# A change to a kernel

A Trainium2 kernel in raw Bass. Each change is traced through the code before it is run; then its result is given, and at the end why.

## The inputs

From the reference program:

~~~python
D_MODEL = 1024
BATCH = 1
SEQ = 1024
DEPTH = 2
CTX_LEN = 256
GRID_W = 64
MIX_W = D_MODEL
FOURIER_W = MIX_W // 4
FOURIER_GROUPS = 4
FOURIER_GD = FOURIER_W // FOURIER_GROUPS
POOL_W = MIX_W // 4
POOL_WINDOWS = (2, 4, 8, 16)
POOL_GD = POOL_W // len(POOL_WINDOWS)
ATTN_W = MIX_W - FOURIER_W - POOL_W
QK_DIM = 64
V_DIM = 2 * QK_DIM
N_HEADS = ATTN_W // V_DIM
QK_W = N_HEADS * 2 * QK_DIM
Q_BLOCK = 128
ROPE_THETA = 10000.0
EPS = 1e-6
A_OFF = 0
B_OFF = A_OFF + FOURIER_W
Q_OFF = B_OFF + POOL_W
K_OFF = Q_OFF + QK_W
V_OFF = K_OFF + QK_W
G_OFF = V_OFF + ATTN_W
IN_W = G_OFF + MIX_W
DEPTH_2 = 1
CHUNK = 64
SUB = 16
N_SUB = CHUNK // SUB
A_HEADS = 8
A_DK = 128
A_KEY = A_HEADS * A_DK
A_DV = D_MODEL // A_HEADS
B_HEADS = 4
B_KEY = D_MODEL // 2
B_DK = B_KEY // B_HEADS
B_DV = D_MODEL // B_HEADS
B_RANK = 16
B_GATE_NORM = 16.0
C_HEADS = 8
C_DK = 128
C_KEY = C_HEADS * C_DK
C_DV = D_MODEL // C_HEADS
C_CONV = 4
C_QKV = 2 * C_KEY + D_MODEL
D_FF = 4 * D_MODEL
def setup_inputs(seed=0):
    out = dict(first_inputs(seed))
    for name, value in second_inputs(seed + 1).items():
        if name != "x":
            out[name + "_2"] = value
    return out
def setup_inputs(seed=0):
    import zlib
    import numpy as np
    out = dict(_drawn_inputs(seed))
    spreads = {}
    factors = {'qk_norm_g': 8.0, 'lam_vecs': 2.81, 'subln_g': 3.789}
    for name, (base, spread) in spreads.items():
        noise = np.random.default_rng([zlib.crc32(name.encode()), seed]).standard_normal(out[name].shape)
        drawn = base * np.exp(spread * noise) if base else spread * noise
        out[name] = jnp.asarray(drawn.astype(out[name].dtype))
    for name, factor in factors.items():
        out[name] = (out[name] * factor).astype(out[name].dtype)
    return out
~~~

## The kernel

This version passes the check below. Parts that the changes do not touch are left out, as marked.

~~~python
from contextlib import ExitStack, contextmanager
import math
import concourse.bass as bass
import concourse.mybir as mybir
F32 = mybir.dt.float32
F32R = mybir.dt.float32r
ALU = mybir.AluOpType
ACT = mybir.ActivationFunctionType
AX = mybir.AxisListType
P = 128
D = 1024
KD = D // P
SEQ, CTX = 1024, 256
NT, NTC = SEQ // P, CTX // P
NTA = NT + NTC
DEPTH = 2
EPS = 1e-6
CH = 512
FW = 256
HEADS, QK, DV = 4, 64, 128
# ... lines 21 to 26 left out
NCK = SEQ // CK
# ... lines 28 to 41 left out
    before = nc.snapshot_sems()
# ... lines 43 to 45 left out
def modulations(C):
    nc, ins = C.nc, C.ins
    NCH = 3 * D // CH
# ... lines 49 to 56 stand in the diff
        w = sb("w", [P, NB, KD, CH])
        bm = sb("bm", [2, DEPTH, 3 * D])
        mrow = sb("mrow", [2, DEPTH, 3 * D])
        ng = sb("ng", [P, DEPTH, KD])
        lv = sb("lv", [P, DEPTH, 4, QK])
        lp = sb("lp", [P, DEPTH, 2, QK])
        ls = sb("ls", [P, DEPTH, 4])
        cr = sb("cr", [4 * 24, P])
        ps = st.enter_context(nc.psum_tensor("m_ps", [P, NB, CH], F32))
        psT = st.enter_context(nc.psum_tensor("m_psT", [P, DEPTH, 16, 2], F32))
        psC = st.enter_context(nc.psum_tensor("m_psC", [P, 4 * 24], F32))
# ... lines 68 to 83 left out
        block = st.enter_context(nc.Block())
        chunk = lambda n: (n // NCH, slice(n % NCH * CH, (n % NCH + 1) * CH))
        @block.sync
        def _(sp):
# ... lines 88 to 100 left out
            for l in range(DEPTH):
                for r in range(2):
                    sp.dma_start(bm[r:r + 1, l, :], ins["b_mod"][l:l + 1, :]).then_inc(s_b, 16)
            with nc.allow_non_contiguous_dma("4 KB of channel vectors each"):
                for l in range(DEPTH):
                    sp.dma_start(ng[:, l, :], ins["norm_g"][l].rearrange("(k p) -> p k", p=P)).then_inc(s_b, 16)
# ... lines 107 to 112 stand in the diff
            sp.dma_start(cr[:], ins["gdn_conv_2"][0].rearrange("j (s p) -> (j s) p", p=P)).then_inc(s_cr, 16)
            for n in range(NB, NCH + NB):
# ... lines 115 to 125 left out
            sp.wait_ge(s_gd, 16 * DEPTH)
# ... lines 127 to 142 left out
        def _(pe):
# ... lines 144 to 151 left out
            for m in range(0, N, 2):
# ... lines 153 to 156 left out
                for k in range(KD):
                    for n in (m, m + 1):
                        half = slice(HALF * (n % 2), HALF * (n % 2 + 1))
# ... lines 160 to 167 left out
        def _(dve):
# ... lines 169 to 177 left out
            def lam_sums():
                dve.wait_ge(s_lv, 16 * DEPTH)
# ... lines 180 to 184 left out
            def lams():
                dve.wait_ge(s_le, 1)
                for l in range(DEPTH):
                    dve.tensor_tensor(C.neglams[l][:], ls[:, l, 3:4], ls[:, l, 2:3], ALU.subtract)
                dve.drain()
                for l in range(DEPTH):
                    lam_init = 0.8 - 0.6 * math.exp(-0.3 * l)
                    dve.tensor_scalar(C.neglams[l][:], C.neglams[l][:], lam_init, None, ALU.subtract)
            dve.wait_ge(s_b, 16 * 3 * DEPTH)
# ... lines 194 to 203 left out
def norm_project(C, tag, x_in, norms, segs, gains=(), next_loads=None):
    nc, ins = C.nc, C.ins
    NB = 8
    SG = 4
    KH = KD // 2
    with ExitStack() as st:
        sb = lambda n, s, dt=F32: st.enter_context(nc.sbuf_tensor(f"{tag}_{n}", s, dt))
        sem = lambda n: nc.alloc_semaphore(f"{tag}_{n}")
        raw = sb("raw", [P, 2, KH, CH])
        wh = sb("wh", [P, 2, KH, CH], F32R)
# ... lines 214 to 221 stand in the diff
        full = sb("full", [P, 2, KD, P])
        ps = st.enter_context(nc.psum_tensor(f"{tag}_ps", [P, NB, CH], F32))
# ... lines 224 to 232 left out
        s_xl = [sem(f"x_loaded{b}") for b in range(XB)]
# ... lines 234 to 244 left out
        block = st.enter_context(nc.Block())
        normed = [(t, r) for t0, m, r in norms for t in range(t0, t0 + m)]
        NN = len(normed)
        part = lambda ap, half, t: ap[:, half * KH:(half + 1) * KH, t * P:(t + 1) * P]
        plan, n0, c0 = [], 0, 0
        for s in segs:
            chunks = s["w"].shape[1] // CH
            per = len(s["tiles"]) if s["kind"] == "token" else 2 * (CH // P)
# ... lines 253 to 263 left out
        def _(pe):
            def product(s, kh, j, u):
                for k in range(KH):
                    kk = kh * KH + k
                    for q, (first, second) in enumerate(((0, 0), (0, 1), (1, 0))):
                        h, w = (C.hi, C.lo)[first], (wh, wl)[second]
                        if s["kind"] == "token":
                            t = s["tiles"][j]
                            lhsT, rhs = h[:, kk, t * P:(t + 1) * P], w[:, kh, k, :]
                        else:
                            cc, half = j // 2, j % 2
# ... lines 275 to 327 left out
        def split_and_take(eng, split, take, units, boundary):
            for q, s in enumerate(plan):
                boundary(q, s)
                def step(i, b, more):
                    c = s["c0"] + s["group"] * i + b
                    if more:
                        eng.wait_ge(s_half, c + 1)
                        split(0, c + 1)
                    for j in units(s):
                        take(s, i, b * s["per"] + j)
                    if more:
                        eng.wait_ge(s_mm, s["n0"] + s["per"] * (s["group"] * i + b + 1))
                        split(1, c + 1)
# ... lines 341 to 353 left out
        def _(act):
            act.sem_inc(s_eA, NB // 2)
            def split(kh, c):
                act.wait_ge(s_raw[kh], 16 * (c + 1))
                act.copy(wh[:, kh], raw[:, kh]).then_inc(s_wh[kh], 1)
# ... lines 359 to 361 left out
            def boundary(q, s):
# ... lines 363 to 369 stand in the diff
                t, r = normed[i]
# ... lines 371 to 378 left out
                act.copy(part(C.hi, 0, t), full[:, i % 2, 0:KH]).then_inc(s_hA, 1)
# ... lines 380 to 389 stand in the diff
        @block.gpsimd
        def _(pool):
# ... lines 392 to 394 left out
            def rest(i):
                t = normed[i][0]
# ... lines 397 to 418 left out
        def _(dve):
            dve.sem_inc(s_eD, NB // 2)
            def split(kh, c):
                dve.wait_ge(s_wh[kh], c + 1)
                dve.tensor_tensor(wl[:, kh], raw[:, kh], wh[:, kh], ALU.subtract).then_inc(s_wl[kh], 1)
# ... lines 424 to 426 left out
            def scaled(i):
# ... lines 428 to 430 left out
                dve.tensor_scalar(xs[:, i % 2, :], xt[:, i % XB, :], rs[:, i:i + 1], None, ALU.mult).then_inc(s_xs, 1)
            def shape(i):
                t, r = normed[i]
# ... lines 434 to 445 left out
            for i in range(NN):
                shape(i)
                if i == 0:
                    for kh in range(2):
                        split(kh, 0)
# ... lines 451 to 455 left out
            split_and_take(dve, split, take, lambda s: () if s["act"] else range(1, s["per"], 2), boundary)
        @block.sync
        def _(sp):
# ... lines 459 to 461 left out
                sp.dma_start(raw[:, kh], s["wv"][:, kh * KH:(kh + 1) * KH, ds(chunk * CH, CH)]).then_inc(s_raw[kh], 16)
# ... lines 463 to 469 stand in the diff
                load(plan[0], kh, 0)
# ... lines 471 to 479 left out
            def step(s, i, b, target, chunk):
# ... lines 481 to 484 left out
                for j in range(s["per"]):
# ... lines 486 to 491 left out
                    if s["kind"] == "token":
                        t = s["tiles"][j]
                        dst = s["out"][t * P:(t + 1) * P, ds((s["group"] * i + b) * CH, CH)]
                    else:
                        cc, half = j // 2, j % 2
                        dst = s["out"][ds((s["group"] * i + b) * CH + cc * P, P), half * CH:(half + 1) * CH]
# ... lines 498 to 522 left out
def seven_products(C, x_in, first, groups, gains):
    nc, ins = C.nc, C.ins
    NB, SG, XB = 8, 4, 4
    KH = KD // 2
    NOPS, UN = 7, 14
    PAD, JOBS = 16, 3 * C_HEADS
    XS = (0, 4, 1, 3, 6, 5, 2)
    NQ = len(groups)
    NU = UN * NQ
    with ExitStack() as st:
        sb = lambda n, s, dt=F32, k=st: k.enter_context(nc.sbuf_tensor(f"p2_{n}", s, dt))
        sem = lambda n: nc.alloc_semaphore(f"p2_{n}")
        raw = C.spare[:].rearrange("p (b k n) -> p b k n", b=4, k=KH)
        R11, R12, R21, R22 = (raw[:, b] for b in range(4))
# ... lines 537 to 548 stand in the diff
        ms = sb("ms", [P, NT])
        rs = sb("rs", [P, NT])
        with ExitStack() as early:
            narrow = sb("narrow", [P, KD, 2 * RANK], F32, early)
            narrow_hi = sb("narrow_hi", [P, KD, 2 * RANK], F32R, early)
            narrow_lo = sb("narrow_lo", [P, KD, 2 * RANK], F32R, early)
        rows = sb("rows", [P, PAD + SEQ])
        cv = C.low
        wh, wl = (xh[4], xh[3]), (xl[4], xl[3])
        plain = (R21, R22)
        xt = lambda i: (U1, U2)[i % XB // 2][:, 2 * (i % 2):2 * (i % 2) + 2, :].rearrange("p a b -> p (a b)")
        xs = lambda i: T[:, 2 * (i % 2):2 * (i % 2) + 2, :].rearrange("p a b -> p (a b)")
        sq = C.low
        ps = st.enter_context(nc.psum_tensor("p2_ps", [P, NB, CH], F32))
        pt = ps[:, NB - 2:NB, :].rearrange("p b (k n) -> p (b k) n", n=P)
        s_raw = [sem(f"plain{h}_loaded") for h in range(2)]
# ... lines 565 to 571 left out
        s_xl = [sem(f"x_loaded{b}") for b in range(XB)]
# ... lines 573 to 639 left out
        z = rows[:, PAD:]
        job_at = {UN * q + p: n for n, (q, p) in enumerate(spots)}
        weight = lambda n, tap: C.cw[:, tap, n // C_HEADS, n % C_HEADS:n % C_HEADS + 1]
        taken = lambda tap: rows[:, PAD - 3 + tap:PAD - 3 + tap + SEQ]
# ... lines 644 to 650 left out
        def _(sp):
            pv = first["w"].rearrange("(k p) n -> p k n", p=P)
            def load(kh, c):
                sp.dma_start(plain[kh], pv[:, kh * KH:(kh + 1) * KH, c * CH:(c + 1) * CH]).then_inc(s_raw[kh], 16)
# ... lines 655 to 661 stand in the diff
            def store_plain(c, u):
                sp.wait_ge(s_eA if u % 2 == 0 else s_eD, 4 * c + u // 2 + 1)
# ... lines 664 to 683 left out
            with nc.allow_non_contiguous_dma("64-byte rows, 128 KB in all"):
# ... lines 685 to 700 left out
            def load_rows(n):
# ... lines 702 to 710 left out
                sp.dma_start(rows[:, PAD:], r[n % C_HEADS * P:(n % C_HEADS + 1) * P, :]).then_inc(s_rl, 16)
# ... lines 712 to 773 left out
        def _(pe):
# ... lines 775 to 863 left out
            for q in range(NQ):
                token = groups[q]["kind"] == "token"
                for i in range(NOPS):
# ... lines 867 to 870 left out
                    for u in range(2):
                        g = UN * q + 2 * i + u
                        pe.wait_ge(s_lo, g + 1)
                        for j in range(4):
# ... lines 875 to 877 left out
                            for k in range(2):
                                kk = 2 * u + k
                                for e, (a, b) in enumerate(((xh, th), (xh, tl), (xl, th))):
# ... lines 881 to 894 left out
        def _(act):
            def split(kh, c):
                act.wait_ge(s_raw[kh], 16 * (c + 1))
                act.copy(wh[kh][:], plain[kh]).then_inc(s_wh[kh], 1)
            def take(c, u):
                n = NB * c + u
                act.wait_ge(s_mm, n + 1)
                if n >= SG:
# ... lines 903 to 909 stand in the diff
                act.wait_ge(s_T, i + 1)
# ... lines 911 to 916 left out
                act.copy(part(xh, 0, i), full[:, i % 2, 0:KH]).then_inc(s_hA, 1)
            def sum_hi(n, b, src):
                act.wait_ge(s_sum, n)
                act.copy(xh[b][:], src).then_inc(s_sh, 1)
            def unit_hi(g):
# ... lines 922 to 930 left out
                act.copy(th[:, g % 2], (R11, T, R21, R12, R22, R11, R21)[i][:, 2 * u:2 * u + 2]).then_inc(s_hi, 1)
            def partial(q, j):
# ... lines 933 to 935 left out
                act.copy(U1[:, j, :], ps[:, 4 * (q % 2) + j, :]).then_inc(s_U, 1)
# ... lines 937 to 969 left out
                act.activation(cv[:], cv[:], ACT.Silu).then_inc(s_cs, 1)
# ... lines 971 to 980 stand in the diff
            split(0, 1)
# ... lines 982 to 984 left out
            split(1, 1)
# ... lines 986 to 990 left out
            sum_hi(1, 5, T[:])
            act.wait_ge(s_half, 2)
            sum_hi(3, 4, U2[:])
# ... lines 994 to 996 left out
            sum_hi(3, 3, U1[:])
# ... lines 998 to 1000 left out
            sum_hi(4, 6, T[:])
# ... lines 1002 to 1027 left out
        def _(pool):
# ... lines 1029 to 1031 left out
            def rest(i):
                pool.wait_ge(s_hA, i + 1)
                pool.tensor_tensor(part(xl, 0, i), full[:, i % 2, 0:KH], part(xh, 0, i), ALU.subtract).then_inc(s_lA, 1)
# ... lines 1035 to 1045 left out
            pool.memset(rows[:, 0:PAD], 0.0).then_inc(s_pad, 1)
# ... lines 1047 to 1060 left out
        def _(dve):
            def split(kh, c):
                dve.wait_ge(s_wh[kh], c + 1)
                dve.tensor_tensor(wl[kh][:], plain[kh], wh[kh][:], ALU.subtract).then_inc(s_wl[kh], 1)
# ... lines 1065 to 1070 left out
            def scaled(i):
# ... lines 1072 to 1074 left out
                dve.tensor_scalar(xs(i), xt(i), rs[:, i:i + 1], None, ALU.mult).then_inc(s_xs, 1)
            def shape(i):
# ... lines 1077 to 1083 left out
                dve.tensor_tensor(part(xl, 1, i), full[:, i % 2, KH:], part(xh, 1, i), ALU.subtract).then_inc(s_lD, 1)
# ... lines 1085 to 1092 left out
            def sum_lo(n, b, src):
                dve.wait_ge(s_sh, n)
                dve.tensor_tensor(xl[b][:], src, xh[b][:], ALU.subtract).then_inc(s_sl, 1)
            def unit_lo(g):
# ... lines 1097 to 1100 left out
                dve.tensor_tensor(tl[:, g % 2], (R11, T, R21, R12, R22, R11, R21)[i][:, 2 * u:2 * u + 2], th[:, g % 2], ALU.subtract).then_inc(s_lo, 1)
            def T1(q):
                for b in range(2):
                    dve.wait_ge(s_R[b], 16 * (q + 1))
                dve.tensor_tensor(R12, R12, R11, ALU.subtract).then_inc(s_T1, 1)
            def T2(q):
                dve.wait_ge(s_R[3], 16 * (q + 1))
                dve.drain()
                dve.tensor_tensor(T[:], R22, R12, ALU.subtract).then_inc(s_T2, 1)
            def T3(q):
                dve.drain()
                dve.tensor_tensor(R11, T[:], R11, ALU.subtract).then_inc(s_T3, 1)
            def T4(q):
                dve.drain()
                dve.tensor_tensor(R21, R21, T[:], ALU.subtract).then_inc(s_T4, 1)
            def joined(q, i, j):
# ... lines 1117 to 1126 left out
                dve.tensor_tensor(to, (U2 if i in (3, 6) else U1)[:, j, :], product, ALU.add).then_inc(s_C, 1)
                if i == 5:
                    dve.tensor_tensor(U2[:, j, :], U2[:, j, :], product, ALU.add).then_inc(s_C, 1)
# ... lines 1130 to 1144 left out
            for i in range(NT):
                shape(i)
                if i == 0:
                    for kh in range(2):
                        split(kh, 0)
                if i + 2 < NT:
                    scaled(i + 2)
            split(0, 1)
            for u in range(1, NB, 2):
                take(0, u)
            split(1, 1)
# ... lines 1156 to 1162 left out
            chain(T[:], (xh[0][:], None), (xh[6][:], sub), (xl[0][:], add), (xl[6][:], sub)).then_inc(s_sum, 1)
            sum_lo(1, 5, T[:])
            chain(U1[:], (xh[6][:], None), (xh[2][:], add), (xl[6][:], add), (xl[2][:], add)).then_inc(s_sum, 1)
            chain(U2[:], (U1[:], None), (xh[0][:], sub), (xl[0][:], sub)).then_inc(s_sum, 1)
            sum_lo(2, 4, U2[:])
            T1(0)
            chain(T[:], (xh[1][:], None), (U2[:], sub), (xl[1][:], add)).then_inc(s_sum, 1)
            for u in range(1, NB, 2):
                take(1, u)
            sum_lo(3, 3, U1[:])
            sum_lo(4, 6, T[:])
            T2(0)
            for g in range(NU):
                q, i, u = g // UN, g % UN // 2, g % 2
                if g % UN == 2:
# ... lines 1178 to 1188 stand in the diff
                        joined(q, i, j)
                if g == 4:
# ... lines 1191 to 1198 left out
def prepare_space(C, l):
    nc, ins = C.nc, C.ins
    tiles = NT if l == DEPTH - 1 else NTA
    NR = 3
# ... lines 1203 to 1205 left out
    own = [("flip", [P, P]), ("G1n", [P, 2, P]), ("ytx", [P, 2, 2, CH + 8]), ("rev", [P, 2, FW]), ("dftc", [P, 2, NTC, CTX]),
           ("band", [P, 5, 4, P]), ("wfb", [P, 2, P]), ("wpb", [P, 2, P]), ("psc", [P, 2, P]), ("G", [P, 2, 2, P]),
           ("ytc", [P, 2, 2, CTX]), ("sq", [P, 2, 2 * 512]), ("ss", [P, 2, 16]), ("rs", [P, 2, 16]), ("nrm", [P, 2, 2 * 512]),
           ("t1", [P, 2 * 512]), ("mixf", [P, tiles, 2 * FW]), ("dft1", [P, NT, CH])]
    early = [("ab", [P, tiles, 2 * FW]), ("dft0", [P, NT, CH]), ("raw", [P, NR, 2 * 512]), ("nyq", [P, 8]), ("chan", [P, 2, P]),
             ("gq", [P, 2, QK]), ("cg", [P, 2, NT, QK]), ("sg", [P, 2, NT, QK])]
    kept = 4 * (2 * HEADS * (SEQ + CTX))
    busy = 4 * (2 * KD * (SEQ + CTX) + 3 * KD * CH + 4 * CH)
    with ExitStack() as st:
        sb = lambda n, s: st.enter_context(nc.sbuf_tensor(f"f{l}_{n}", s, F32))
# ... lines 1216 to 1218 left out
        F.tensors += [sb(n, s) for n, s in early]
    ab, dft0, raw, nyq, chan, gq, cg, sg = F.tensors[len(own):]
    sem = lambda n: nc.alloc_semaphore(f"f{l}_{n}")
# ... lines 1222 to 1249 left out
def prepare(C, l, F):
    nc, ins = C.nc, C.ins
    last = l == DEPTH - 1
    tiles = NT if last else NTA
    NR = F.NR
    with ExitStack() as st:
        sem = lambda n: nc.alloc_semaphore(f"f{l}_{n}")
# ... lines 1257 to 1260 left out
        py = lambda d: ps[:, d % 2, :]
# ... lines 1262 to 1265 left out
        pr = lambda t: ps[:, t % 2, 0:FW]
# ... lines 1267 to 1285 left out
        s_o = sem("branch_out")
# ... lines 1287 to 1292 left out
        HALF = NT // 2
# ... lines 1294 to 1299 left out
        def _(sp):
# ... lines 1301 to 1322 left out
            sp.wait_ge(s_st, 16 * tiles)
        @block.tensor
        def _(pe):
# ... lines 1326 to 1371 left out
            def turned_rows(t):
# ... lines 1373 to 1379 left out
                from_columns(pr(t), lambda g, c: ytx[:, g, c, k:k + P], negated).then_inc(s_r, 1)
            def branch_out(t):
                n = at[t]
                if n < 2:
                    pe.wait_ge(s_pc, tiles)
# ... lines 1385 to 1396 left out
                mm.then_inc(s_o, 1)
# ... lines 1398 to 1440 left out
        def _(act):
            def squares(n):
# ... lines 1443 to 1446 left out
                act.activation(sq[:, n % 2, a:z], raw[:, n % NR, a:z], ACT.Square).then_inc(s_sq, 1)
# ... lines 1448 to 1458 left out
            def take_context_dft(d):
                g, c = d // 2, d % 2
                act.wait_ge(s_y, UX + d + 1)
                act.copy(ytc[:, g, c, :], py(d)[:, 0:CTX]).then_inc(s_yc, 1)
# ... lines 1463 to 1465 left out
            def take_turned(t):
                act.wait_ge(s_r, turned.index(t) + 1)
                if t >= 6:
                    act.wait_ge(s_o, at[t - 2] + 1)
                act.copy(rev[:, t % 2, :], pr(t)).then_inc(s_rc, 1)
            def take_out(t):
                act.wait_ge(s_o, at[t] + 1)
# ... lines 1473 to 1530 left out
        def _(dve):
# ... lines 1532 to 1547 left out
            def normed(n):
# ... lines 1549 to 1580 left out
            for n in range(NTA):
                normed(n)
                if n + 2 < NTA:
                    sums(n + 2)
def attention_out(C, l, x_in, x_out):
    nc, ins = C.nc, C.ins
    SCALE = QK ** -0.5
# ... lines 1588 to 1593 stand in the diff
        wh = sb("wh", [P, KD, D], F32R)
        wl = sb("wl", [P, KD, D], F32R)
        yTh = sb("yTh", [P, 2, KD, P], F32R)
        yTl = sb("yTl", [P, 2, KD, P], F32R)
        pr = sb("pr", [P, 2, 2, SEQ + CTX])
# ... lines 1599 to 1613 left out
        sq = up
        xt = sb("xt", [P, 2, D])
        gate = sb("gate", [P, D])
        ps = st.enter_context(nc.psum_tensor(f"a{l}_ps", [P, 8, CH], F32))
        scx = lambda m: ps[:, 2 * m:2 * m + 2, :].rearrange("p a b -> p (a b)")
        scc = lambda m: ps[:, 4, m * CTX:(m + 1) * CTX]
# ... lines 1620 to 1639 left out
        s_o = sem("pv_done")
# ... lines 1641 to 1654 left out
        for n in range(HEADS * (tiles + 2)):
# ... lines 1656 to 1659 left out
            if n < U:
# ... lines 1661 to 1665 left out
        def _(sp):
# ... lines 1667 to 1673 left out
            def load_x(t):
                if t >= 2:
                    sp.wait_ge(s_xs[t % 2], 16 * (t // 2))
                sp.dma_start(xt[:, t % 2, :], x_in(t)).then_inc(s_x[t % 2], 16)
            def store_x(t):
                sp.wait_ge(s_xu, t + 1)
                sp.dma_start(x_out(t), xt[:, t % 2, :]).then_inc(s_xs[t % 2], 16)
# ... lines 1681 to 1688 left out
                load_x(t)
            sp.dma_start(gate[:], C.gate_dram[l][0].partition_broadcast(P)).then_inc(s_gate, 16)
# ... lines 1691 to 1696 stand in the diff
                if t + 2 < tiles:
                    load_x(t + 2)
            for b in range(2):
                sp.wait_ge(s_xs[b], 16 * (tiles // 2))
        @block.tensor
        def _(pe):
            def scores(n):
# ... lines 1704 to 1708 left out
                pe.matmul(scc(0), lhs(0), rhs(0, SEQ, SEQ + CTX), start=True, stop=True).then_inc(s_c, 1)
# ... lines 1710 to 1715 left out
                pe.matmul(scc(1), lhs(1), rhs(1, SEQ, SEQ + CTX), start=True, stop=True).then_inc(s_s, 1)
            def turn_y(t):
                pe.wait_ge(s_y, t + 1)
                for r in range(2):
                    if r == 0:
                        pe.wait_ge(s_tc, ring_y[t])
                    else:
                        pe.wait_ge(s_oc, min(U, HEADS * (t + 1) + 2))
# ... lines 1724 to 1748 left out
            def values(n):
# ... lines 1750 to 1759 left out
                mm.then_inc(s_o, 1)
            def product(t, half, part):
                if part == 0:
                    if 2 * t + half > 0:
                        pe.wait_ge(s_up, 2 * t + half)
# ... lines 1765 to 1775 left out
            for n in range(HEADS * (tiles + 2)):
# ... lines 1777 to 1784 left out
                to, half, part = out_piece(t, h)
# ... lines 1786 to 1790 left out
        def _(act):
# ... lines 1792 to 1807 left out
            def take_y(t):
                for r in range(2):
                    act.wait_ge(s_t, ring_y[t] + r + 1)
                    if t >= 2 and r == 0:
                        act.wait_ge(s_po, 2 * (t - 1))
                    act.copy(yTh[:, t % 2, 4 * r:4 * r + 4, :].rearrange("p a b -> p (a b)"), tp(r)).then_inc(s_tc, 1)
# ... lines 1814 to 1840 left out
        def _(dve):
# ... lines 1842 to 1876 left out
            def take(n):
                t, h = unit(n)
                dve.wait_ge(s_o, n + 1)
                dve.tensor_scalar(oa[:, t % 2, h * DV:(h + 1) * DV], tp(1)[:, 0:P], ri[:, n % 2, 0:1], None, ALU.mult).then_inc(s_oc, 1)
            def sums(t):
# ... lines 1882 to 1884 left out
                dve.tensor_reduce(ms[:, t % 2, :], sq[:].rearrange("p (h n) -> p h n", h=HEADS), AX.X, ALU.add).then_inc(s_ms, 1)
# ... lines 1886 to 1906 left out
            def update(t, half):
                b, c = t % 2, slice(half * CH, (half + 1) * CH)
                dve.wait_ge(s_po, 2 * t + half + 1)
# ... lines 1910 to 1922 left out
            def split_y(t):
                for r in range(2):
                    dve.wait_ge(s_tc, ring_y[t] + r + 1)
                    two = (slice(None), t % 2, slice(4 * r, 4 * r + 4))
                    dve.tensor_tensor(yTl[two], tp(r).rearrange("p (a b) -> p a b", b=P), yTh[two], ALU.subtract).then_inc(s_yl, 1)
            maxima(0)
            for n in range(HEADS * (tiles + 2)):
# ... lines 1930 to 1940 left out
                to, half, part = out_piece(t, h)
# ... lines 1942 to 1954 left out
def gated_linear(C):
    nc, ins = C.nc, C.ins
    H = A_HEADS + B_HEADS
    VA, VB = D // A_HEADS, D // B_HEADS
    LV = 6
    NB = LV + 2
# ... lines 1961 to 1972 left out
    with ExitStack() as st:
        sb = lambda n, s, dt=F32: st.enter_context(nc.sbuf_tensor(f"g_{n}", s, dt))
        sem = lambda n: nc.alloc_semaphore(f"g_{n}")
# ... lines 1976 to 1994 left out
        sq = sb("sq", [P, 2, VB])
# ... lines 1996 to 2023 left out
        s_o = sem("o_done")
# ... lines 2025 to 2055 left out
        def _(sp):
            def load(n):
                b = n % 3
                if n >= 3:
                    sp.wait_ge(s_o, NP * (n - 2))
# ... lines 2061 to 2072 left out
            def load_v(n):
                dv = width(n)
                v0 = N_AI + n * dv if first(n) else N_BV + (n - A_HEADS) * dv
                if n >= 2:
                    sp.wait_ge(s_o, NP * (n - 1))
# ... lines 2078 to 2113 left out
        def _(act):
# ... lines 2115 to 2122 left out
            def exps(p):
# ... lines 2124 to 2126 left out
                if hf >= RING and j == 0:
                    act.wait_ge(s_o, HP * (hf - RING + 1))
# ... lines 2129 to 2156 left out
            for m in range(M):
# ... lines 2158 to 2166 left out
                act.wait_ge(s_o, m + 1)
# ... lines 2168 to 2189 left out
        def _(dve):
# ... lines 2191 to 2212 left out
            def mask(m):
# ... lines 2214 to 2216 left out
                if m >= 2:
                    dve.wait_ge(s_o, m - 1)
                dve.tensor_reduce(am[:, m % 2], products[:].rearrange("p l t -> p t l"), AX.X, ALU.add).then_inc(s_am, 1)
            def states(m):
# ... lines 2221 to 2223 left out
                if m >= 2:
                    dve.wait_ge(s_o, m - 1)
# ... lines 2226 to 2286 left out
        def _(pe):
# ... lines 2288 to 2348 left out
            def outputs(m):
# ... lines 2350 to 2364 left out
                mm.then_inc(s_o, 1)
# ... lines 2366 to 2390 left out
def gated_delta(C):
    nc, ins = C.nc, C.ins
# ... lines 2393 to 2397 left out
    with ExitStack() as st:
        sb = lambda n, s: st.enter_context(nc.sbuf_tensor(f"d_{n}", s, F32))
        sem = lambda n: nc.alloc_semaphore(f"d_{n}")
# ... lines 2401 to 2405 left out
        cv, sq = C.conv, C.squares
# ... lines 2407 to 2455 left out
        def _(sp):
# ... lines 2457 to 2480 left out
            def first_factors(h):
                c = h * CK
                done = STEPS * (h - 1)
                for b, (rows, c0), step in ((0, (C.pn_dram, N_AG + c), 4), (3, (C.pn_dram, N_BG + c), 3), (2, (C.o_dram[1], c), 5), (1, (C.pn_dram, N_M + c), 6)):
                    if h > 0:
                        sp.wait_ge(s["multiplied"], done + step)
                    sp.dma_start(TG[b], columns(rows, c0)).then_inc(s_tg[b], 16)
# ... lines 2488 to 2514 left out
        def _(act):
# ... lines 2516 to 2520 left out
            def rows(g, bank):
# ... lines 2522 to 2532 left out
            def tokens_step(g, step):
# ... lines 2534 to 2540 left out
                elif step == 0:
# ... lines 2542 to 2544 left out
                    act.activation(sq[:], qk[:], ACT.Square).then_inc(s["qk_squared"], 1)
# ... lines 2546 to 2721 left out
        def _(dve):
# ... lines 2723 to 2743 left out
            def square_sums(g):
                dve.wait_ge(s["qk_squared"], g + 1)
                dve.tensor_reduce(ss[:], sq[:], AX.X, ALU.add).then_inc(s["sums"], 1)
            def normed(g):
# ... lines 2748 to 2845 left out
        def _(pe):
# ... lines 2847 to 2852 left out
            def rows(g, bank):
# ... lines 2854 to 2999 left out
def closing(C, out):
    nc, ins = C.nc, C.ins
    KH = KD // 2
    HT = NT // 2
    NQ = FF // D
    NOPS, UN, ADDS = 7, 14, 28
# ... lines 3006 to 3013 left out
    def layout(tag, *items):
        with ExitStack() as k:
            return [k.enter_context(nc.sbuf_tensor(f"z{tag}_{n}", s, dt)) for n, s, dt in items]
    with ExitStack() as st:
        sem = lambda n: nc.alloc_semaphore(f"z_{n}")
# ... lines 3019 to 3025 left out
        (raw, xh3, xl3, xh5, xl5, th, tl, T, xh1, xl1, xh2, xl2, xh4, xl4, xl6, stg, U2, U1, xh6) = layout(
            "u", ("raw", [P, 4, KH, CH], F32), ("xh3", quad, R), ("xl3", quad, R), ("xh5", quad, R), ("xl5", quad, R),
            ("th", [P, 2, 2, CH], R), ("tl", [P, 2, 2, CH], R), ("T", quad, F32), ("xh1", quad, R), ("xl1", quad, R), ("xh2", quad, R),
            ("xl2", quad, R), ("xh4", quad, R), ("xl4", quad, R), ("xl6", quad, R), ("stg", quad, F32), ("U2", quad, F32), ("U1", quad, F32),
            ("xh6", quad, R))
# ... lines 3031 to 3036 left out
        xh, xl = (xh0, xh1, xh2, xh3, xh4, xh5, xh6), (xl0, xl1, xl2, xl3, xl4, xl5, xl6)
# ... lines 3038 to 3065 left out
        s_o = sem("merge_product_done")
# ... lines 3067 to 3077 left out
        s_xl = sem("x_lo")
# ... lines 3079 to 3123 left out
        def _(sp):
# ... lines 3125 to 3128 left out
            def load_x(t):
# ... lines 3130 to 3132 left out
                sp.dma_start(xr[:, t % 2, :], C.x_dram[DEPTH - 1][t * P:(t + 1) * P, :]).then_inc(s_x[t % 2], 16)
# ... lines 3134 to 3231 left out
        def _(pe):
# ... lines 3233 to 3239 left out
            def product(t, h):
# ... lines 3241 to 3246 left out
                mm.then_inc(s_o, 1)
# ... lines 3248 to 3298 left out
            for n in range(2 * NP - 1):
                if n < NOPS:
                    pe.wait_ge(s_xl, READY[n])
# ... lines 3302 to 3322 left out
        def _(act):
            def take_y(t):
                if t >= 2:
                    act.wait_ge(s_o, 2 * (t - 1))
                act.wait_ge(s_T, t + 1)
                act.copy(yh[:, t % 2], pt).then_inc(s_Tc, 1)
            def square(t):
                act.wait_ge(s_o, 2 * t + 2)
# ... lines 3331 to 3334 left out
            def norm_rows(t):
                act.wait_ge(s_xf, t + 1)
                if t > 0:
                    act.wait_ge(s_nT, t)
                act.activation(xs[:], xr[:, t % 2, :], ACT.Square, accum_out=nms[:, t % 2, 0:1]).then_inc(s_nm, 1)
                act.wait_ge(s_nr, t + 1)
                act.activation(xs[:], xr[:, t % 2, :], ACT.Copy, scale=nms[:, t % 2, 1:2]).then_inc(s_nx, 1)
# ... lines 3342 to 3347 left out
            def x_hi(b, src):
                act.copy(xh[b][:], src[:]).then_inc(s_xh, 1)
# ... lines 3350 to 3366 left out
            def partial(q, j):
# ... lines 3368 to 3372 left out
                act.copy(U1[:, j, :], tile(NOPS * q, j)).then_inc(s_U, 1)
# ... lines 3374 to 3376 left out
            def row_sums(t, half, rows):
                act.activation(waste, rows[:, t % HT, :], ACT.Square, accum_out=ms[:, t, half:half + 1]).then_inc(s_sq, 1)
                act.drain()
            act.wait_ge(C.s_w_out, 16)
# ... lines 3381 to 3387 stand in the diff
                if t >= 2:
                    norm_take(t - 2)
# ... lines 3390 to 3392 left out
                if t == NT - 1:
                    act.wait_ge(s_T, NT)
                    unit_hi(0)
# ... lines 3396 to 3403 stand in the diff
            for n in range(ALL):
# ... lines 3405 to 3427 left out
                elif n == 5:
                    act.wait_ge(s_xl, 6)
# ... lines 3430 to 3458 left out
        def _(pool):
            def norm_root(t):
                pool.wait_ge(s_nm, t + 1)
                inverse_root(C, pool, nms[:, t % 2, 1:2], nms[:, t % 2, 0:1], D).then_inc(s_nr, 1)
            def row_root(t, sums):
                pool.wait_ge(s_sq, sums)
                pool.tensor_tensor(ms[:, t, 2:3], ms[:, t, 0:1], ms[:, t, 1:2], ALU.add)
                pool.drain()
                inverse_root(C, pool, ms[:, t, 3:4], ms[:, t, 2:3], D).then_inc(s_rs, 1)
            for t in range(NT):
                pool.wait_ge(s_sm, t + 1)
                inverse_root(C, pool, ms2[:, t % 2, 1:2], ms2[:, t % 2, 0:1], D).then_inc(s_ss, 1)
                if t >= 1:
                    norm_root(t - 1)
            norm_root(NT - 1)
            def squared(n):
                pool.wait_ge(s_r, n + 1)
# ... lines 3476 to 3484 left out
        def _(dve):
# ... lines 3486 to 3492 left out
            def x_lo(n, b, src):
                dve.wait_ge(s_xh, n)
                dve.tensor_tensor(xl[b][:], src[:], xh[b][:], ALU.subtract).then_inc(s_xl, 1)
# ... lines 3496 to 3513 left out
            def T1(q):
                for b in range(2):
                    dve.wait_ge(s_R[b], 16 * (q + 1))
                dve.tensor_tensor(R12, R12, R11, ALU.subtract).then_inc(s_T1, 1)
            def T2(q):
                dve.wait_ge(s_R[3], 16 * (q + 1))
                dve.drain()
                dve.tensor_tensor(T[:], R22, R12, ALU.subtract).then_inc(s_T2, 1)
            def T3(q):
                dve.drain()
                dve.tensor_tensor(R11, T[:], R11, ALU.subtract).then_inc(s_T3, 1)
            def T4(q):
                dve.wait_ge(s_R[2], 16 * (q + 1))
                dve.drain()
                dve.tensor_tensor(R21, R21, T[:], ALU.subtract).then_inc(s_T4, 1)
# ... lines 3529 to 3563 left out
            def joined(q, i, j):
# ... lines 3565 to 3567 left out
                if i == 2 or i == 3:
                    to = (U2 if i == 2 else U1)[:, j, :]
# ... lines 3570 to 3574 left out
                dve.tensor_tensor(to, (U2 if i in (3, 6) else U1)[:, j, :], tile(n, j), ALU.add).then_inc(s_C, 1)
                if i == 5:
                    dve.tensor_tensor(U2[:, j, :], U2[:, j, :], tile(n, j), ALU.add).then_inc(s_C, 1)
# ... lines 3578 to 3582 left out
            def gain(rows, half):
                dve.tensor_tensor(rows[:], rows[:], post[:, half * CH:(half + 1) * CH].unsqueeze(1).to_broadcast(quad), ALU.mult)
# ... lines 3585 to 3592 left out
            def split_y(t):
                dve.wait_ge(s_Tc, t + 1)
                if t >= 2:
                    dve.wait_ge(s_o, 2 * (t - 1))
                dve.tensor_tensor(yl[:, t % 2], pt, yh[:, t % 2], ALU.subtract).then_inc(s_Tl, 1)
            for half in range(2):
# ... lines 3599 to 3605 stand in the diff
                    split_y(t + 1)
                if t == NT - 2:
                    x_lo(1, 0, A11)
                if t == NT - 1:
                    dve.wait_ge(s_o, 2 * NT - 2)
                    unit_lo(0)
                    dve.wait_ge(s_o, 2 * NT - 1)
                    x_lo(2, 1, A12)
                    dve.wait_ge(s_o, 2 * NT)
                    unit_lo(1)
                tail_y(t)
            early, late = slice(0, 3 * P), slice(3 * P, CH)
            dve.wait_ge(s_nc, NT - 1)
            x_sums(early, False)
            for n in range(ALL):
# ... lines 3621 to 3630 left out
                if n == 0:
# ... lines 3632 to 3634 left out
                    fourth_sum(early)
# ... lines 3636 to 3692 left out
def second_block(C, out, x_in):
    nc, ins = C.nc, C.ins
    C.pt_dram = nc.dram_tensor("pt_dram", (T_BF + B_HEADS * P, SEQ), F32, kind="Internal").ap()
    C.pn_dram = nc.dram_tensor("pn_dram", (SEQ, N_M + 3 * D), F32, kind="Internal").ap()
    C.row_dram = nc.dram_tensor("row_dram", (2, C_HEADS * NCK, CK), F32, kind="Internal").ap()
    C.o_dram = [nc.dram_tensor(f"o{b}_dram", (SEQ, D), F32, kind="Internal").ap() for b in "abc"]
    with ExitStack() as s2:
        sb = lambda n, shape, dt=F32, k=s2: k.enter_context(nc.sbuf_tensor(n, shape, dt))
        C.ab = sb("ab2", [P, NT, 2 * C_HEADS])
        C.sums = sb("sums", [P, 8 + 4 * NT])
        s4 = s2.enter_context(ExitStack())
        spare = sb("spare", [P, KD * D], F32, s4)
        C.normed = spare[:, B_HEADS * SEQ:].rearrange("p (b c n) -> p b c n", b=2, c=NCK)
        C.gates = spare[:].rearrange("p (b c n) -> p b c n", b=8, c=NCK)
        C.s_cv = [nc.alloc_semaphore(f"d_convolved_loaded{b}") for b in range(2)]
        with fresh_semaphores(nc):
            with ExitStack() as s3:
# ... lines 3710 to 3712 left out
                C.s_lt_in = [nc.alloc_semaphore(f"g_log_decay_loaded{b}") for b in range(2)]
                C.s_in = [nc.alloc_semaphore(f"g_head_loaded{b}") for b in range(3)]
# ... lines 3715 to 3732 left out
        with fresh_semaphores(nc):
            C.s_w_out = nc.alloc_semaphore("w_out_loaded")
# ... lines 3735 to 3737 left out
def tables():
# ... lines 3739 to 3765 left out
    half = QK // 2
# ... lines 3767 to 3791 left out
def build(nc, ins, out):
    C = Shared()
    C.nc, C.ins = nc, ins
    C.x_dram = [nc.dram_tensor(f"x{l}_dram", (SEQ + CTX, D), F32, kind="Internal").ap() for l in range(DEPTH)]
    def input_rows(t):
        return ins["x"][0, t * P:(t + 1) * P, :] if t < NT else ins["ctx"][0, (t - NT) * P:(t - NT + 1) * P, :]
    def stored_rows(l):
        return lambda t: C.x_dram[l][t * P:(t + 1) * P, :]
    x_of = [input_rows] + [stored_rows(l) for l in range(DEPTH)]
    C.p_dram = nc.dram_tensor("p_dram", (SEQ + CTX, INW), F32, kind="Internal").ap()
    with ExitStack() as st:
        sb = lambda n, s, k=st: k.enter_context(nc.sbuf_tensor(n, s, F32))
        C.ident = sb("ident", [P, P])
        C.minus_half = sb("minus_half", [P, 16])
        C.n_eps = sb("n_eps", [P, len(NORMED), 16])
        C.ones = sb("ones", [P, P])
        C.shifts = [sb(f"shift{l}", [P, 2, KD]) for l in range(DEPTH)]
        C.scales = [sb(f"scale{l}", [P, 2, KD]) for l in range(DEPTH)]
        C.neglams = [sb(f"neglam{l}", [P, 16])[:, 0:1] for l in range(DEPTH)]
        C.zero_shift = sb("zero_shift", [P, 2, KD])
        C.mix_scale = sb("mix_scale", [P, 2, KD])
        C.mlp_scale = sb("mlp_scale", [P, 2, KD])
        C.bg = sb("bg", [P, 16])
        C.wg = sb("wg", [RANK, B_HEADS * P])
# ... lines 3816 to 3826 stand in the diff
                    C.hi = s2.enter_context(nc.sbuf_tensor(f"hi{l}", [P, KD, SEQ + CTX], F32R))
                    C.lo = s2.enter_context(nc.sbuf_tensor(f"lo{l}", [P, KD, SEQ + CTX], F32R))
                    w = ins["w_in"][l]
                    c = slice(K0, G0) if last else slice(0, INW)
                    norm_project(C, f"p{l}", x_of[l], [(0, NT, 0), (NT, NTC, 1)], [
                                         dict(w=w, out=C.p_dram, kind="token", tiles=range(NT)),
                                         dict(w=w[:, c], out=C.p_dram[:, c], kind="token", tiles=range(NT, NTA))], next_loads=space.next_loads)
                with ExitStack() as s1:
                    C.qT = sb(f"qT{l}", [P, HEADS, SEQ + CTX], s1)
                    C.kT = sb(f"kT{l}", [P, HEADS, SEQ + CTX], s1)
# ... lines 3837 to 3842 stand in the diff
        "ln_mlp_post_2", "w_in_2", "hgrn_lb_logits_2", "gla_w_gk_2", "gla_b_gk_2", "gdn_conv_2",
        "gdn_a_log_2", "gdn_dt_bias_2", "hgrn_onorm_2", "gla_onorm_2", "gdn_onorm_2", "w_out_2",
        "w_up_2", "w_down_2"]
def kernel(**inputs):
# ... lines 3847 to 3852 left out
    ins = {n: nc.dram_tensor(n, a.shape, F32, kind="ExternalInput").ap() for n, a in arrays.items()}
    out = nc.dram_tensor("out", (1, SEQ, D), F32, kind="ExternalOutput").ap()
# ... lines 3855 to 3857 left out
~~~

## The check

Each version is built for the chip and then run in the instruction-level simulator with its race detector on. The run must end, and the outputs must be finite and agree with the reference within bounds. A version can fail by a data race, a semaphore race, a deadlock, NaN or inf, wrong values, a read of memory that it has not written, or a refusal by the build. The simulator fills memory that was never written with NaN and refuses most reads of bytes that still belong to an earlier tile.

## Change 1, to the kernel above

~~~diff
--- before.py
+++ after.py
@@ -49,8 +49,11 @@
     NB = 4
     N = DEPTH * NCH
     with ExitStack() as st:
-        sb = lambda n, s: st.enter_context(nc.sbuf_tensor(f"m_{n}", s, F32))
+        sb = lambda n, s, k=st: k.enter_context(nc.sbuf_tensor(f"m_{n}", s, F32))
         sem = lambda n: nc.alloc_semaphore(f"m_{n}")
+        with ExitStack() as early:
+            sb("below", [P, 2 * KD * (SEQ + CTX) + 3 * KD * CH + 4 * CH + D], early)
+            first_x = sb("first_x", [P, 4, D], early)
         cT = sb("cT", [P, KD, 2])
         HALF = P // 2
         sc = sb("sc", [P, KD, HALF])
@@ -107,6 +110,7 @@
             for n in range(2, NB):
                 load(n)
             sp.dma_start(C.ident[:], ins["t_ident"]).then_inc(s_id, 16)
+            sp.dma_start(first_x[:], ins["x"][0, 0:4 * P, :].rearrange("(t p) n -> p t n", p=P)).then_inc(C.s_first[0], 16)
             for l in range(DEPTH):
                 sp.dma_start(lv[:, l], ins["lam_vecs"][l].rearrange("a b -> (a b)").partition_broadcast(P)
                              .rearrange("p (a b) -> p a b", a=4)).then_inc(s_lv, 16)
@@ -214,8 +218,8 @@
         wl = sb("wl", [P, 2, KH, CH], F32R)
         stg = sb("stg", [P, SG, CH])
         XB = 4
+        sq = sb("sq", [P, D])
         xt = sb("xt", [P, XB, D])
-        sq = sb("sq", [P, D])
         ms = sb("ms", [P, NTA])
         rs = sb("rs", [P, NTA])
         xs = sb("xs", [P, 2, D])
@@ -363,7 +367,10 @@
                 if s["act"]:
                     act.wait_ge(s_eD, s["n0"] // 2 + NB // 2)
             def square(i):
-                act.wait_ge(s_xl[i % XB], 16 * (i // XB + 1))
+                if i < XB:
+                    act.wait_ge(C.s_first_x, 16)
+                else:
+                    act.wait_ge(s_xl[i % XB], 16 * (i // XB))
                 act.activation(sq[:], xt[:, i % XB, :], ACT.Square, accum_out=ms[:, i:i + 1]).then_inc(s_ms, 1)
                 act.drain()
             def shape(i):
@@ -380,10 +387,11 @@
             square(0)
             square(1)
             for i in range(NN):
+                if i == 0:
+                    split(0, 0)
                 shape(i)
                 if i == 0:
-                    for kh in range(2):
-                        split(kh, 0)
+                    split(1, 0)
                 for n in squared(i):
                     square(n)
             split_and_take(act, split, take, lambda s: range(0, s["per"], 1 if s["act"] else 2), boundary)
@@ -463,7 +471,8 @@
             def load_x(i):
                 if i >= XB:
                     sp.wait_ge(s_xs, i - XB + 1)
-                sp.dma_start(xt[:, i % XB, :], x_in(normed[i][0])).then_inc(s_xl[i % XB], 16)
+                if i >= XB:
+                    sp.dma_start(xt[:, i % XB, :], x_in(normed[i][0])).then_inc(s_xl[i % XB], 16)
             for i in range(2):
                 load_x(i)
             for kh in range(2):
@@ -537,12 +546,16 @@
         th = sb("th", [P, 2, 2, CH], F32R)
         tl = sb("tl", [P, 2, 2, CH], F32R)
         stg = sb("stg", [P, SG, CH])
+        xh, xl = [None] * 7, [None] * 7
+        xl[3], xh[4] = sb("xl3", [P, KH, CH], F32R), sb("xh4", [P, KH, CH], F32R)
+        T = sb("T", [P, KH, CH])
+        for b in (0, 1, 2):
+            xh[b], xl[b] = sb(f"xh{b}", [P, KH, CH], F32R), sb(f"xl{b}", [P, KH, CH], F32R)
+        xh[3] = sb("xh3", [P, KH, CH], F32R)
         U1 = sb("U1", [P, KH, CH])
         U2 = sb("U2", [P, KH, CH])
-        T = sb("T", [P, KH, CH])
-        xh, xl = [None] * 7, [None] * 7
-        for b in (0, 1, 2, 3, 4, 6):
-            xh[b], xl[b] = sb(f"xh{b}", [P, KH, CH], F32R), sb(f"xl{b}", [P, KH, CH], F32R)
+        xl[4] = sb("xl4", [P, KH, CH], F32R)
+        xh[6], xl[6] = sb("xh6", [P, KH, CH], F32R), sb("xl6", [P, KH, CH], F32R)
         with ExitStack() as early:
             full = sb("full", [P, 2, KD, P], F32, early)
         xh[5], xl[5] = sb("xh5", [P, KH, CH], F32R), sb("xl5", [P, KH, CH], F32R)
@@ -655,7 +668,8 @@
             def load_x(i):
                 if i >= XB:
                     sp.wait_ge(s_xs, i - XB + 1)
-                sp.dma_start(xt(i), x_in(i)).then_inc(s_xl[i % XB], 16)
+                if i >= XB:
+                    sp.dma_start(xt(i), x_in(i)).then_inc(s_xl[i % XB], 16)
             def load_block(q, b):
                 v = groups[q]["w"].rearrange("(k p) n -> p k n", p=P)
                 sp.dma_start(raw[:, b], v[:, (b // 2) * KH:(b // 2 + 1) * KH, (b % 2) * CH:(b % 2 + 1) * CH]).then_inc(s_R[b], 16)
@@ -903,7 +917,10 @@
                     act.wait_ge(s_st[u % SG], 16 * (n // SG))
                 act.copy(stg[:, u % SG, :], ps[:, u, :]).then_inc(s_eA, 1)
             def square(i):
-                act.wait_ge(s_xl[i % XB], 16 * (i // XB + 1))
+                if i < XB:
+                    act.wait_ge(C.s_first_x, 16)
+                else:
+                    act.wait_ge(s_xl[i % XB], 16 * (i // XB))
                 act.activation(sq[:], xt(i), ACT.Square, accum_out=ms[:, i:i + 1]).then_inc(s_ms, 1)
                 act.drain()
             def shape(i):
@@ -971,10 +988,11 @@
             square(0)
             square(1)
             for i in range(NT):
+                if i == 0:
+                    split(0, 0)
                 shape(i)
                 if i == 0:
-                    for kh in range(2):
-                        split(kh, 0)
+                    split(1, 0)
                 for n in squared(i):
                     square(n)
             act.wait_ge(s_half, 1)
@@ -1178,11 +1196,11 @@
                     T3(q)
                 elif g % UN == 4:
                     T4(q)
-                elif g % UN == 12 and q + 1 < NQ:
-                    T1(q + 1)
                 elif g % UN == 13 and q + 1 < NQ:
                     T2(q + 1)
                 unit_lo(g + 2)
+                if g % UN == 12 and q + 1 < NQ:
+                    T1(q + 1)
                 if u == 1 and i >= 1:
                     dve.drain()
                     for j in range(4):
@@ -1588,6 +1606,7 @@
     lam_init = 0.8 - 0.6 * math.exp(-0.3 * l)
     tiles = NT if l == DEPTH - 1 else NTA
     U = HEADS * tiles
+    next_at = 0 if l < DEPTH - 1 else 680
     with ExitStack() as st:
         sb = lambda n, s, dt=F32: st.enter_context(nc.sbuf_tensor(f"a{l}_{n}", s, dt))
         sem = lambda n: nc.alloc_semaphore(f"a{l}_{n}")
@@ -1691,6 +1710,10 @@
             for t in range(tiles):
                 if t + 2 < tiles:
                     load(t + 2)
+                if t == tiles - 1:
+                    sp.wait_ge(s_o, U)
+                    first_x = pr[:].rearrange("p a b n -> p (a b n)")[:, next_at:next_at + 4 * D].rearrange("p (t n) -> p t n", t=4)
+                    sp.dma_start(first_x, C.x_dram[l][0:4 * P, :].rearrange("(t p) n -> p t n", p=P)).then_inc(C.s_first[l + 1], 16)
                 store_x(t)
                 if t == NT - 1 and tiles > NT:
                     sp.dma_start(gate[:], C.gate_dram[l][1].partition_broadcast(P)).then_inc(s_gate, 16)
@@ -3381,7 +3404,8 @@
             for half in range(2):
                 for kh in range(2):
                     act.copy(wh[half][kh][:], quarter(w, half, kh)).then_inc(s_wh, 1)
-            take_y(0)
+                if half == 0:
+                    take_y(0)
             for t in range(NT):
                 if t + 1 < NT:
                     take_y(t + 1)
@@ -3396,8 +3420,10 @@
                     unit_hi(1)
                     act.wait_ge(s_o, 2 * NT - 1)
                     x_hi(1, A12)
+                if t == NT - 1:
+                    norm_rows(t - 1)
                 square(t)
-                if t >= 1:
+                if 1 <= t < NT - 1:
                     norm_rows(t - 1)
             norm_take(NT - 2)
             norm_rows(NT - 1)
@@ -3599,7 +3625,8 @@
                 for kh in range(2):
                     dve.wait_ge(s_wh, 2 * half + kh + 1)
                     dve.tensor_tensor(quarter(wl, half, kh), quarter(w, half, kh), wh[half][kh][:], ALU.subtract).then_inc(s_wl, 1)
-            split_y(0)
+                if half == 0:
+                    split_y(0)
             dve.wait_ge(s_post, 16)
             for t in range(NT):
                 if t + 1 < NT:
@@ -3816,11 +3843,13 @@
         C.cw = sb("cw", [P, 4, 3, C_HEADS])
         C.mix_dram = nc.dram_tensor("mix_dram", (SEQ + CTX, 2 * FW), F32, kind="Internal").ap()
         C.gate_dram = [nc.dram_tensor(f"gate{l}_dram", (2, D), F32, kind="Internal").ap() for l in range(DEPTH)]
+        C.s_first = [nc.alloc_semaphore(f"first_rows_loaded{l}") for l in range(DEPTH + 1)]
         with fresh_semaphores(nc):
             modulations(C)
         for l in range(DEPTH):
             last = l == DEPTH - 1
             C.shift, C.scale, C.neglam = C.shifts[l], C.scales[l], C.neglams[l]
+            C.s_first_x = C.s_first[l]
             with fresh_semaphores(nc):
                 space = prepare_space(C, l)
                 with ExitStack() as s2:
@@ -3837,6 +3866,7 @@
                     prepare(C, l, space)
                     C.v_sb = sb(f"v{l}", [P, NTA, 512], s1)
                     attention_out(C, l, x_of[l], x_of[l + 1])
+        C.s_first_x = C.s_first[DEPTH]
         second_block(C, out, x_of[DEPTH])
 _INS = ["x", "c", "ctx", "c_ctx", "norm_g", "w_mod", "b_mod", "w_in", "w_fourier", "w_pool", "pool_scale",
         "qk_norm_g", "lam_vecs", "subln_g", "w_out", "ln_mix_pre_2", "ln_mix_post_2", "ln_mlp_pre_2",
~~~

### Trace

1. Hunks in order.
 - `modulations`: a released pad `below` and `first_x` [P,4,D]; one DMA of x rows 0..511, incrementing `C.s_first[0]`.
 - `norm_project`: `sq` placed before `xt`; `square(i)` waits on `C.s_first_x` for i<4, else on `s_xl` at one trip less; `split(0,0)` ahead of `shape(0)`; `load_x` skips i<4.
 - `seven_products`: tensor order changed (U1, U2 move); the same wait, load and split edits; `T1(q+1)` after `unit_lo(g+2)` at g%UN==12.
 - `attention_out`: at the last tile, SP waits `s_o >= U`, then loads four tiles of x rows into `pr` at `next_at`.
 - `closing`: `take_y(0)` and `split_y(0)` after half 0; ACT's `norm_rows(NT-2)` ahead of `square(NT-1)`.
 - `build`: three `s_first` semaphores and `C.s_first_x`.

2. Does `first_x` land where `xt` of layer 0 stands? In floats: `below` = 20480 + 12288 + 2048 + 1024 = 35840. In `norm_project`, hi and lo take 20480, raw/wh/wl 12288, stg 2048, sq 1024, so `xt` starts at 35840. The sizes agree. The live tensors of `modulations` (w 16384, bm 6144, mrow 6144, the rest about 2500) end near 31200, below 35840. No collision with its own buffers.

3. Semaphore life and counts. `C.s_first` is allocated before `with fresh_semaphores(nc)`, so it is in the snapshot taken there. Each is incremented once by 16 and waited at 16. For `s_xl`, i=4 waits 16*(4//4)=16, the first increment of slot 0; i=8 waits 32, the second. Slot 3 at i=7 waits 16. Counts agree in both functions. Hidden waits in `scaled` are not printed; the printed consumers agree.

4. Layer 0 attention, target layer 1 `xt`. qT and kT 10240, v 5120, wh and wl 16384, yTh and yTl 4096: `pr` starts at 35840, with `next_at` 0. It matches. The slice ends at 4096 of 5120 floats. For layer 1, 680+4096=4776 <= 5120. The target U1 is at 168 (ab2, sums) + 8192 (spare) + th/tl/stg 6144 + xl3/xh4 4096 + T 2048 + six 12288 + xh3 2048 = 34984, plus what the left-out lines of `second_block` allocate ahead of `seven_products`; 36520 needs 1536 there. `C.low` accounts for 1024 if it is [P,D]; the remaining 512 lies in unprinted lines. Not decided.

5. Is `x_dram[l]` rows 0..511 stored before it is read back? For tiles=10, `load_x(8)` waits `s_xs[0] >= 64` (stores 0,2,4,6) and `load_x(9)` waits `s_xs[1] >= 64`. For tiles=8, `load_x(6)` and `load_x(7)` each wait 48, covering stores 0..5. The DMA reads rows of stores 0..3, all landed by the full count, the only order the Trainium skill's DMA page grants. `s_o >= U` follows the last `values`, so PE's transposes of `pr` precede it. Closed.

6. Could SP's wait `s_o >= U` stall the loop? It comes at t=tiles-1, after `load_x(tiles-1)` was issued at t=tiles-3. The remaining store is only needed by SP's final waits. `values(U-1)` needs no store of the last tile. No cycle on these lines.

7. `T1(q+1)` after `unit_lo(g+2)` at g%UN==12: g+2 is unit 0 of the next group, which reads R11, while `T1` writes R12 from R11. Reading R11 first is harmless. The early `split(0,0)` on ACT waits only `s_raw[0]`, fed by an SP load with no dependence on `shape(0)`.

8. `closing`, `take_y(0)` after half 0. ACT then has `s_wh`=2; DVE's first half waits 1 and 2, then `split_y(0)` waits `s_Tc >= 1`, given by ACT. DVE's waits on 3 and 4 follow, and ACT reaches them after `take_y(0)`. What PE waits for before its first transpose is left out, so that part stays open; between ACT and DVE the orders match.

9. `closing`, `norm_rows(t-1)` before `square(t)` at t=NT-1=7. `norm_rows(6)` does `act.wait_ge(s_xf, 7)`, `act.wait_ge(s_nT, 6)`, a square with `.then_inc(s_nm, 1)`, making `s_nm`=7, then `act.wait_ge(s_nr, t + 1)`, that is `s_nr >= 7`. Who raises `s_nr` to 7? Only Pool's `norm_root`, in the loop
 `pool.wait_ge(s_sm, t + 1)` / `inverse_root(... ms2 ...).then_inc(s_ss, 1)` / `if t >= 1: norm_root(t - 1)`.
 Trip t=0 calls no norm_root; t=1 calls `norm_root(0)`, giving `s_nr`=1; t=6 calls `norm_root(5)`, giving 6. `norm_root(6)`, the seventh increment, stands in trip t=7, behind `pool.wait_ge(s_sm, 8)`.

10. What gives `s_sm` its eighth increment? It guards `ms2[:, 7 % 2, 0:1]`, the sum of squares of product tile 7. ACT's `square(t)` starts with `act.wait_ge(s_o, 2 * t + 2)`, tile t's two merge halves, so this sum comes from `square(7)`, directly or through a sum on another engine; the increment line itself is among lines 3331 to 3334. The changed ACT issues `square(7)` after `norm_rows(6)`.

11. Run the end by hand. ACT: in `norm_rows(6)`, waiting `s_nr >= 7` with the value 6. Pool: in trip 7, waiting `s_sm >= 8` with the value 7. The increment to 8 lies behind ACT's wait, and the increment to 7 behind Pool's. In the old order `square(7)` came first, then Pool passed and `norm_root(6)` released `norm_rows(6)`. At a middle trip, t=3, the new code keeps that order: `square(3)`, then `norm_rows(2)`, with Pool's trip 3 giving `s_nr`=3. Only the last trip turns round, and Pool's stream is untouched by the diff. The Trainium skill's hang page names an unsatisfiable set of semaphore waits as a usual kernel-level cause.

12. Weighing. The address of U1 against `next_at` 680 rests on unprinted lines and is only possible trouble. The wait cycle between ACT and Pool at the last tile of `closing` holds on every schedule, since both streams are in order. The forecast is a hang in the closing phase.

Verdict before the run: it deadlocks (chance of passing: 5 in 100).

### Result

The version read memory that it had not written, or went out of bounds.

~~~text
RuntimeError: Attempt to read data for sbuf tensor p0_xt (id: 69) accessed memory that's potentially conflicting with
  - m_first_x (line 52, 
~~~

## Trying a fix

The message, cut after "line 52,", names a read through `p0_xt` of bytes tied to `m_first_x`. `modulations` fills `first_x`, releases its place, and `norm_project` allocates `xt` there: 20480 + 12288 + 2048 + 1024 = 35840 floats in. The new `i >= XB` in `load_x` means that `xt` never writes row tiles 0 to 3, yet `square(0)` reads them. Equal addresses do not transfer ownership, so the early rows need their original handle. Layer 1 repeats the slip with `pr`, as does `seven_products` with `U1` and `U2`. Publishing `C.first_x` cures all three and keeps the early loads; reloading would undo them. Steps 9 to 11 also find a separate, hidden wait cycle: Pool needs `s_sm` 8 before `norm_root(6)`, while ACT needs `s_nr` 7 before `square(7)`. Moving that root forward on Pool removes it.

~~~diff
--- before.py
+++ after.py
@@ -54,5 +54,5 @@
         with ExitStack() as early:
             sb("below", [P, 2 * KD * (SEQ + CTX) + 3 * KD * CH + 4 * CH + D], early)
-            first_x = sb("first_x", [P, 4, D], early)
+            C.first_x = sb("first_x", [P, 4, D], early)
         cT = sb("cT", [P, KD, 2])
         HALF = P // 2
@@ -111,5 +111,5 @@
                 load(n)
             sp.dma_start(C.ident[:], ins["t_ident"]).then_inc(s_id, 16)
-            sp.dma_start(first_x[:], ins["x"][0, 0:4 * P, :].rearrange("(t p) n -> p t n", p=P)).then_inc(C.s_first[0], 16)
+            sp.dma_start(C.first_x[:], ins["x"][0, 0:4 * P, :].rearrange("(t p) n -> p t n", p=P)).then_inc(C.s_first[0], 16)
             for l in range(DEPTH):
                 sp.dma_start(lv[:, l], ins["lam_vecs"][l].rearrange("a b -> (a b)").partition_broadcast(P)
@@ -220,5 +220,6 @@
         XB = 4
         sq = sb("sq", [P, D])
-        xt = sb("xt", [P, XB, D])
+        sb("xt", [P, XB, D])
+        xt = C.first_x
         ms = sb("ms", [P, NTA])
         rs = sb("rs", [P, NTA])
@@ -570,5 +571,5 @@
         wh, wl = (xh[4], xh[3]), (xl[4], xl[3])
         plain = (R21, R22)
-        xt = lambda i: (U1, U2)[i % XB // 2][:, 2 * (i % 2):2 * (i % 2) + 2, :].rearrange("p a b -> p (a b)")
+        xt = lambda i: C.first_x[:, i, :] if i < XB else (U1, U2)[i % XB // 2][:, 2 * (i % 2):2 * (i % 2) + 2, :].rearrange("p a b -> p (a b)")
         xs = lambda i: T[:, 2 * (i % 2):2 * (i % 2) + 2, :].rearrange("p a b -> p (a b)")
         sq = C.low
@@ -1713,6 +1714,6 @@
                 if t == tiles - 1:
                     sp.wait_ge(s_o, U)
-                    first_x = pr[:].rearrange("p a b n -> p (a b n)")[:, next_at:next_at + 4 * D].rearrange("p (t n) -> p t n", t=4)
-                    sp.dma_start(first_x, C.x_dram[l][0:4 * P, :].rearrange("(t p) n -> p t n", p=P)).then_inc(C.s_first[l + 1], 16)
+                    C.first_x = pr[:].rearrange("p a b n -> p (a b n)")[:, next_at:next_at + 4 * D].rearrange("p (t n) -> p t n", t=4)
+                    sp.dma_start(C.first_x, C.x_dram[l][0:4 * P, :].rearrange("(t p) n -> p t n", p=P)).then_inc(C.s_first[l + 1], 16)
                 store_x(t)
                 if t == NT - 1 and tiles > NT:
@@ -3493,7 +3494,9 @@
                 inverse_root(C, pool, ms[:, t, 3:4], ms[:, t, 2:3], D).then_inc(s_rs, 1)
             for t in range(NT):
+                if t == NT - 1:
+                    norm_root(t - 1)
                 pool.wait_ge(s_sm, t + 1)
                 inverse_root(C, pool, ms2[:, t % 2, 1:2], ms2[:, t % 2, 0:1], D).then_inc(s_ss, 1)
-                if t >= 1:
+                if 1 <= t < NT - 1:
                     norm_root(t - 1)
             norm_root(NT - 1)
~~~

Each early row is now read through the handle that its DMA wrote, while `sb("xt", ...)` still reserves the space and adds no bytes. Semaphore counts stay the same. On Pool, `norm_root(6)` precedes the wait for `s_sm` 8, so ACT can reach `square(7)`. The main risks are `next_at` 680, which needs 1536 floats in left-out lines, and left-out waits in `closing`. Both look likely to hold, so a pass is favoured. Chance of passing: 66 in 100.

The patched version passed the check.

The run confirms the combined patch, which was not run on a chip; no hunk was tested alone. The handle changes leave layer 0's bytes, loads and waits as they were, so they only quiet the check there; "cures" in the try says too much. By step 4's addresses the same holds for layer 1. For `seven_products` it rests on left-out lines, as `next_at` 680 does, and no run showed the refusal at either place. Moving `norm_root(6)` forward changes the order on Pool. The wait cycle that it addresses was never shown by a run, and the try states it flatly although the increment of `s_sm` is in left-out lines. No early load is given up.

## Why change 1 failed

The check's own rule decides: most reads of bytes that still belong to an earlier tile are refused, whatever the semaphores say, and this one was. Before the change `load_x` wrote `xt` itself for every i. A chip knows no tensor names; after the full 16 the data has landed (the Trainium skill, DMA page). For this read only the checker objects. For the likely second fault, two in-order engines must not each hold back the increment that the other awaits.

The trace in hindsight. Step 2 stopped short: "The sizes agree." is true, but the step tested only the address and never asked under which name the bytes were written. The check's sentence on bytes of an earlier tile, beside `if i >= XB:` in `load_x`, was the clue. Steps 3 and 4 repeated the omission for the waits, layer 1's `xt` and `U1`/`U2`. The printed lines do not bear out step 2's end near 31200 either: the printed tensors of `modulations` that stay live sum to 30120 floats, with lines 68 to 83 left out, and that too is below 35840.

Step 12 ranked the hang first, though layer 0's projection runs long before `closing`.

The cycle of steps 9 to 11 likely stands, but no run reached it: the failing version stopped earlier, and the patched version calls `norm_root(t - 1)` before `pool.wait_ge(s_sm, t + 1)` at the last tile.

To carry over. When a change prefetches data for a later phase at a matching SBUF address, check that the read goes through the tensor that was written, as well as the address and the wait. Rank several faults of the run by program order when the phase of one ends before the phase of the other begins.
